# A change to a kernel

A Trainium2 kernel in Tile. Each change is traced through the code before it is run; then its result is given, and at the end why.

## The inputs

From the reference program:

~~~python
D_MODEL = 2048
BATCH = 1
SEQ = 256
DEPTH = 1
RWKV_HEAD_DIM = 64
RWKV_HEADS = (D_MODEL // 2) // RWKV_HEAD_DIM
RWKV_DIM = RWKV_HEADS * RWKV_HEAD_DIM
DECAY_LORA = 64
ICLR_LORA = 64
GATE_LORA = 160
ATTN_HEAD_DIM = 64
ATTN_Q_HEADS = (D_MODEL // 2) // ATTN_HEAD_DIM
ATTN_KV_HEADS = max(1, ATTN_Q_HEADS // 8)
ATTN_GROUP = ATTN_Q_HEADS // ATTN_KV_HEADS
WINDOW = 128
FFN_DIM = 4 * D_MODEL
NORM_EPS = 1e-6
RWKV_GN_EPS = 64e-5
N_BRANCHES = 2
RWKV_COLS = 3 * RWKV_DIM + DECAY_LORA + ICLR_LORA + GATE_LORA
ATTN_Q_COLS = ATTN_Q_HEADS * ATTN_HEAD_DIM
ATTN_KV_COLS = ATTN_KV_HEADS * ATTN_HEAD_DIM
ATTN_COLS = ATTN_Q_COLS + 2 * ATTN_KV_COLS
GATE_COLS = N_BRANCHES * D_MODEL
IN_COLS = RWKV_COLS + ATTN_COLS + GATE_COLS
kernel_name = "hybrid_rwkv7_swa_sink_alibi_block"
_first_inputs = setup_inputs
~~~

The reference program's inputs, by name, type and shape:

~~~text
x: float32 [1, 256, 2048]
c: float32 [1, 2048]
w_ada: float32 [1, 2048, 12288]
b_ada: float32 [1, 12288]
norm1_gain: float32 [1, 2048]
w_in: float32 [1, 2048, 8736]
b_in: float32 [1, 8736]
rwkv_mix: float32 [1, 3360]
rwkv_w0: float32 [1, 1024]
rwkv_w2: float32 [1, 64, 1024]
rwkv_a0: float32 [1, 1024]
rwkv_a2: float32 [1, 64, 1024]
rwkv_g2: float32 [1, 160, 1024]
rwkv_k_k: float32 [1, 1024]
rwkv_k_a: float32 [1, 1024]
rwkv_r_k: float32 [1, 16, 64]
rwkv_ln_w: float32 [1, 1024]
rwkv_ln_b: float32 [1, 1024]
attn_sinks: float32 [1, 16]
w_branch_rwkv: float32 [1, 1024, 2048]
w_branch_attn: float32 [1, 1024, 2048]
w_out: float32 [1, 2048, 2048]
norm2_gain: float32 [1, 2048]
w_up: float32 [1, 2048, 8192]
w_down: float32 [1, 8192, 2048]
final_gain: float32 [2048]
~~~

## The kernel

This version passes the check below. Parts that the changes do not touch are left out, as marked.

~~~python
import math
from contextlib import ExitStack
import numpy as np
import concourse.bass as bass
import concourse.tile as tile
from concourse import mybir
from concourse._compat import with_exitstack
F32 = mybir.dt.float32
F32R = mybir.dt.float32r
AF = mybir.ActivationFunctionType
ALU = mybir.AluOpType
AX = mybir.AxisListType
PSUM = bass.MemoryType.PSUM
P = 128
T = 256
D = 2048
KC = D // P
C = 1024
FFN = 4 * D
HQ = 16
WIN = 128
L = 64
RAWB = 3
RATE_BG = 0.55
RATES = [1.0, 1.25, 1.25, 1.8]
NCH = T // L
NORM_EPS = 1e-6
GN_EPS = 64e-5
KAPPA = -math.exp(-0.5)
O_R, O_K, O_V, O_WD, O_GD = 0, 1024, 2048, 3072, 3200
O_Q, O_AK, O_GR, O_GA = 3360, 4384, 4640, 6688
K_ID, K_BO, K_MT, K_B2, K_LV, K_DI, K_RS, K_ON, K_I16 = 0, 128, 256, 384, 386, 450, 834, 1094, 1222
K_N = 1478
def _constants():
    k = np.zeros((P, K_N), np.float32)
    p = np.arange(P)
    k[:, K_ID:K_ID + P] = np.eye(P)
    k[:, K_BO:K_BO + P] = (p[:, None] // L) == (p[None, :] // L)
    s = (p % L)[:, None]
    t = np.arange(L)[None, :]
    k[:, K_MT:K_MT + L] = t > s
    k[:, K_MT + L:K_MT + 2 * L] = t >= s
    k[:, K_B2:K_B2 + 2] = (p[:, None] // L) == np.arange(2)[None, :]
    tt_, ss_ = s, t
    k[:, K_LV:K_LV + L] = (tt_ // 32 == ss_ // 32) & ((tt_ // 16) % 2 == 1) & ((ss_ // 16) % 2 == 0)
    k[:, K_I16:K_I16 + 256] = np.eye(16).reshape(1, -1)
    q = p[:, None]
    j = np.arange(P)[None, :]
    far = np.float32(1e30)
    own = np.where(q >= j, q - j, far)
# ... lines 51 to 53 left out
    k[:, K_DI + P:K_DI + 2 * P] = np.where((dp >= 0) & (dp < WIN), dp, far)
    rs = np.ones((NCH, L + 1), np.float32)
    rs[:, 0] = 0
    k[:, K_RS:K_RS + NCH * (L + 1)] = rs.reshape(1, -1)
    k[:, K_ON:K_ON + P] = 1.0
    return k
@with_exitstack
def hybrid_block(ctx: ExitStack, tc, x, c, w_ada, b_ada, norm1_gain, w_in, b_in, rwkv_mix, rwkv_w0,
                 rwkv_w2, rwkv_a0, rwkv_a2, rwkv_g2, rwkv_k_k, rwkv_k_a, rwkv_r_k, rwkv_ln_w,
                 rwkv_ln_b, attn_sinks, w_branch_rwkv, w_branch_attn, w_out, norm2_gain, w_up,
                 w_down, final_gain, consts, out):
    nc = tc.nc
    V, S, G, TE = nc.vector, nc.scalar, nc.gpsimd, nc.tensor
    const = ctx.enter_context(tc.tile_pool(name="const", bufs=1))
    wp = ctx.enter_context(tc.tile_pool(name="wp", bufs=2))
    hp = ctx.enter_context(tc.tile_pool(name="hp", bufs=1))
    mm = ctx.enter_context(tc.tile_pool(name="mm", bufs=3, space=PSUM))
    gv = ctx.enter_context(tc.tile_pool(name="gv", bufs=1, space=PSUM))
    ax = ctx.enter_context(tc.tile_pool(name="ax", bufs=4, space=PSUM))
    uid = [0]
    def nm(s):
        uid[0] += 1
        return f"{s}_{uid[0]}"
    def ps_mm():
        return mm.tile([P, 512], F32, tag="mm", name=nm("mm"))
    def ps_ax():
        return ax.tile([P, 512], F32, tag="ax", name=nm("ax"))
    kt = const.tile([P, K_N], F32, name="kt")
    nc.sync.dma_start(kt[:], consts)
    ident = kt[:, K_ID:K_ID + P]
    bones = kt[:, K_BO:K_BO + P]
    ones = kt[:, K_ON:K_ON + P]
    colA = const.tile([P, P], F32, name="colA")
    colB = const.tile([P, 72], F32, name="colB")
    colC = const.tile([P, 96], F32, name="colC")
    cpad = const.tile([P, KC, 32], F32, name="cpad")
    omm = const.tile([P, 27], F32, name="omm")
    bom = const.tile([P, 27], F32, name="bom")
    sc1 = const.tile([P, KC], F32, name="sc1")
    sh1 = const.tile([P, KC], F32, name="sh1")
    sc2 = const.tile([P, KC], F32, name="sc2")
    sh2 = const.tile([P, KC], F32, name="sh2")
    gtc = const.tile([P, 2 * KC], F32, name="gtc")
    kam = const.tile([P, 8], F32, name="kam")
    sinkb = const.tile([P, HQ], F32, name="sinkb")
    A_BR, A_BL, A_BQ, A_BK, A_BG, A_MX, A_ML, A_G1, A_C = 0, 24, 27, 35, 37, 69, 93, 96, 112
    B_W0, B_A0, B_KK, B_KA, B_RK, B_LW, B_LB, B_G2 = 0, 8, 16, 24, 32, 40, 48, 56
    st_ctx = ExitStack()
    st = st_ctx.enter_context(tc.tile_pool(name="st", bufs=1, reuse_waits="tile"))
    rowA = st.tile([P, P], F32, name="rowA")
    rowB = st.tile([P, P], F32, name="rowB")
    rowC = st.tile([96, P], F32, name="rowC")
    G.memset(rowA[:], 0.0)
    G.memset(cpad[:], 0.0)
    def rows(dst, r0, src, n):
        nc.sync.dma_start(dst[r0:r0 + n, :], src.rearrange("(a b) -> a b", b=P))
    rows(rowA, A_C, c, 16)
    rows(rowA, A_G1, norm1_gain, 16)
    xt = st.tile([P, 2, D], F32, name="xt")
    for tb in range(2):
        nc.sync.dma_start(xt[:, tb, :], x[tb * P:(tb + 1) * P, :])
    rows(rowC, 0, b_ada, 96)
    rows(rowA, A_BR, b_in[0:3328], 26)
    nc.sync.dma_start(rowA[26:27, 0:32], b_in[3328:3360].rearrange("(a b) -> a b", a=1))
    rows(rowA, A_BQ, b_in[O_Q:O_Q + 42 * P], 42)
    rows(rowA, A_MX, rwkv_mix[0:3328], 26)
    nc.sync.dma_start(rowA[95:96, 0:32], rwkv_mix[3328:3360].rearrange("(a b) -> a b", a=1))
    for r0, src, n in ((B_W0, rwkv_w0, 8), (B_A0, rwkv_a0, 8), (B_KK, rwkv_k_k, 8),
                       (B_KA, rwkv_k_a, 8), (B_RK, rwkv_r_k, 8), (B_LW, rwkv_ln_w, 8),
                       (B_LB, rwkv_ln_b, 8), (B_G2, norm2_gain, 16)):
        rows(rowB, r0, src, n)
    nc.sync.dma_start(sinkb[:], attn_sinks.rearrange("(a b) -> a b", a=1).broadcast_to([P, HQ]))
    for row, colt, n in ((rowA, colA, P), (rowC, colC, 96), (rowB, colB, 72)):
        pa = ps_ax()
        TE.transpose(pa[:, 0:n], row[0:n, :], kt[0:n, K_ID:K_ID + n])
        V.tensor_copy(colt[:], pa[:, 0:n])
    S.activation(cpad[:, :, 0], colA[:, A_C:A_C + KC], AF.Sigmoid)
    V.tensor_tensor(cpad[:, :, 0], cpad[:, :, 0], colA[:, A_C:A_C + KC], op=ALU.mult)
    V.tensor_scalar(kam[:], colB[:, B_KA:B_KA + 8], -1.0, 1.0, op0=ALU.mult, op1=ALU.add)
    V.tensor_scalar(omm[:], colA[:, A_MX:A_MX + 27], -1.0, 1.0, op0=ALU.mult, op1=ALU.add)
    V.tensor_tensor(bom[:], omm[:], colA[:, 0:27], op=ALU.mult)
    def ada_part(seg, part, dst, gain=None, pool=None):
        col0 = seg * D + part * 512
        pg = gv.tile([P, 512], F32, tag="gv", name=nm("gv"))
        for q in range(4):
            if pool is None:
                t = wp.tile([P, 4, 512], F32, tag="raw", bufs=RAWB, name=nm("ada"))
            else:
                t = pool.tile([P, 4, 512], F32, tag="ada", bufs=4, name=nm("ada"))
            nc.sync.dma_start(t[:], w_ada[q * 512:(q + 1) * 512, col0:col0 + 512]
                              .rearrange("(a p) n -> p a n", p=P))
            for a in range(4):
                TE.matmul(pg[32 * a:32 * a + 32, :], lhsT=cpad[:, 4 * q + a, :], rhs=t[:, a, :],
                          start=(q == 0), stop=(q == 3))
            yield
        acc = wp.tile([P, 512], F32, tag="acc", bufs=1, name=nm("acc"))
        S.copy(acc[:], pg[:])
        ps = ps_ax()
        for j in range(4):
            TE.matmul(ps[:, j:j + 1], lhsT=acc[:, j * P:(j + 1) * P], rhs=ones[:, 0:1], start=True, stop=True)
        o = dst[:, 4 * part:4 * part + 4]
        k0 = seg * KC + 4 * part
        V.tensor_tensor(o, ps[:, 0:4], colC[:, k0:k0 + 4], op=ALU.add)
        if gain is not None:
            V.scalar_tensor_tensor(o, in0=o, scalar=1.0, in1=gain[:, 4 * part:4 * part + 4],
                                   op0=ALU.add, op1=ALU.mult)
    def ada_vec(seg, dst, gain=None):
        for part in range(4):
            yield from ada_part(seg, part, dst, gain)
    def drain(g):
        for _ in g:
            pass
    def rows_of(dst, wide, cols):
        V.tensor_copy(wide[:], cols.unsqueeze(2).broadcast_to([P, KC, P]))
        for j in range(4):
            ps = ps_ax()
            for i in range(4):
                TE.matmul(ps[:, i * P:(i + 1) * P], lhsT=wide[:, 4 * j + i, :], rhs=ident, start=True, stop=True)
            S.copy(dst[:, j * 512:(j + 1) * 512], ps[:])
    bg, side = [], []
    rate = {"bg": 0.0, "side": 0.0}
    owed = {"bg": 0.0, "side": 0.0}
    def advance(queue):
        while queue:
            try:
                next(queue[0])
                return
            except StopIteration:
                queue.pop(0)
    def pulse():
        for n, queue in (("bg", bg), ("side", side)):
            owed[n] += rate[n]
            while owed[n] >= 1.0:
                owed[n] -= 1.0
                advance(queue)
    def finish(queue):
        while queue:
            advance(queue)
    def split(raw, n, width):
        step = max(1, 1024 // width)
        for a in range(0, n, step):
            m = min(step, n - a)
            hi = wp.tile([P, m, width], F32R, tag="whi", bufs=4, name=nm("whi"))
            lo = wp.tile([P, m, width], F32R, tag="wlo", bufs=4, name=nm("wlo"))
            S.copy(hi[:], raw[:, a:a + m, :])
            V.tensor_tensor(lo[:], raw[:, a:a + m, :], hi[:].bitcast(F32), op=ALU.subtract)
            yield a, m, hi, lo
    def feed(ps, w, kblocks, k0, nk, c0, widths, xh, xl):
        width = sum(widths)
        raw = wp.tile([P, nk, width], F32, tag="raw", bufs=RAWB, name=nm("raw"))
        nc.sync.dma_start(raw[:], w.rearrange("(kc p) n -> p kc n", p=P)[:, k0:k0 + nk, c0:c0 + width])
        for a, n, hi, lo in split(raw, nk, width):
            for kk in range(n):
                k = k0 + a + kk
                o = 0
                for j, m in enumerate(widths):
                    for i, (wt, xx) in enumerate(((hi, xh), (hi, xl), (lo, xh))):
                        TE.matmul(ps[0:m, j * T:(j + 1) * T], lhsT=wt[:, kk, o:o + m], rhs=xx[:, k, :],
                                  start=(k == 0 and i == 0 and j == 0), stop=(k == kblocks - 1 and i == 2),
                                  skip_group_check=True)
                    o += m
        pulse()
    def cols_product(w, kblocks, c0, widths, xh, xl):
        ps = ps_mm()
        for k0 in range(0, kblocks, 8):
            feed(ps, w, kblocks, k0, 8, c0, widths, xh, xl)
        return ps
    def rows_product(w, kb0, kblocks, c0, uh, ul):
        pss = [ps_mm(), ps_ax()]
        wv = w.rearrange("(kc p) n -> p kc n", p=P)
        for k0 in range(0, kblocks, 4):
            raw = wp.tile([P, 4, 512], F32, tag="raw", bufs=RAWB, name=nm("raw"))
            nc.sync.dma_start(raw[:], wv[:, kb0 + k0:kb0 + k0 + 4, c0:c0 + 512])
            for a, n, hi, lo in split(raw, 4, 512):
                for kk in range(n):
                    k = k0 + a + kk
                    for tb in range(2):
                        sl = slice(tb * P, (tb + 1) * P)
                        for i, (uu, wt) in enumerate(((uh, hi), (uh, lo), (ul, hi))):
                            TE.matmul(pss[tb][:], lhsT=uu[:, k, sl], rhs=wt[:, kk, :],
                                      start=(k == 0 and i == 0), stop=(k == kblocks - 1 and i == 2))
            pulse()
        return pss
    st_s = st.tile([P, 8], F32, name="st_s")
    sq = st.tile([P, D], F32, name="sq")
    xnT = st.tile([P, KC, T], F32, name="xnT")
    def rstd_of(dst, ss, n, eps):
        V.tensor_scalar(dst, ss, 1.0 / n, eps, op0=ALU.mult, op1=ALU.add)
        S.activation(dst, dst, AF.Sqrt)
        V.reciprocal(dst, dst)
    for tb in range(2):
        S.activation(sq[:], xt[:, tb, :], AF.Square, accum_out=st_s[:, tb:tb + 1])
    rstd_of(st_s[:, 2:4], st_s[:, 0:2], D, NORM_EPS)
    S.activation(xt[:, 0, :], xt[:, 0, :], AF.Copy, scale=st_s[:, 2:3])
    V.tensor_scalar(xt[:, 1, :], xt[:, 1, :], st_s[:, 3:4], None, op0=ALU.mult)
    for k2 in range(KC // 2):
        ps = ps_ax()
        for i in range(2):
            for tb in range(2):
                k = 2 * k2 + i
                TE.transpose(ps[:, i * T + tb * P:i * T + (tb + 1) * P], xt[:, tb, k * P:(k + 1) * P], ident)
        S.copy(xnT[:, 2 * k2:2 * k2 + 2, :].rearrange("p a b -> p (a b)"), ps[:])
    hA = hp.tile([P, KC, T], F32R, tag="hA", name="h_hi")
    hB = hp.tile([P, KC, T], F32R, tag="hB", name="h_lo")
    first = [(O_WD, ps_mm), (O_AK, ps_mm), (O_Q, ps_mm), (O_Q + 256, ps_ax), (O_Q + 512, ps_ax), (O_Q + 768, ps_ax)]
    early = {}
    for part in range(4):
        drain(ada_part(1, part, sc1, colA[:, A_G1:A_G1 + KC], st))
        drain(ada_part(0, part, sh1, None, st))
        for k in range(4 * part, 4 * part + 4):
            V.tensor_scalar(xnT[:, k, :], xnT[:, k, :], sc1[:, k:k + 1], sh1[:, k:k + 1],
                            op0=ALU.mult, op1=ALU.add)
            S.copy(hA[:, k, :], xnT[:, k, :])
            V.tensor_tensor(hB[:, k, :], xnT[:, k, :], hA[:, k, :].bitcast(F32), op=ALU.subtract)
        for c0, mk in first:
            if part == 0:
                early[c0] = mk()
            feed(early[c0], w_in, KC, 4 * part, 4, c0, [P, P], hA, hB)
    st_ctx.close()
    mx_ctx = ExitStack()
    mx = mx_ctx.enter_context(tc.tile_pool(name="mx", bufs=1, reuse_waits="tile"))
    def shifted(dst, ps, m, j):
        mix, om = colA[0:m, A_MX + j:A_MX + j + 1], omm[0:m, j:j + 1]
        S.activation(dst[:, 1:T], ps[:, 1:T], AF.Identity, bias=colA[0:m, j:j + 1], scale=om)
        S.activation(dst[:, 0:1], ps[:, 0:1], AF.Identity, bias=bom[0:m, j:j + 1], scale=om)
        V.scalar_tensor_tensor(dst[:, 1:T], in0=ps[:, 0:T - 1], scalar=mix, in1=dst[:, 1:T],
                               op0=ALU.mult, op1=ALU.add)
    tw = mx.tile([P, T], F32, name="tw")
    sgd = mx.tile([P, T], F32, name="sgd")
    sgd2 = mx.tile([32, T], F32, name="sgd2")
    ps = early[O_WD]
    shifted(tw, ps[:, 0:T], P, 24)
    S.activation(tw[0:L, :], tw[0:L, :], AF.Tanh)
    shifted(sgd, ps[:, T:2 * T], P, 25)
    S.activation(sgd[:], sgd[:], AF.Sigmoid)
    def tl(tag, shape=(T,), bufs=1, dt=F32):
        return mx.tile([P] + list(shape), dt, tag=tag, bufs=bufs, name=nm(tag))
    sgx = tl("sgx", (NCH, L + 1))
    G.memset(sgx[:, :, 0:1], 0.0)
    sbd = [[tl(f"sbd{i}{j}", (P,)) for j in range(2)] for i in range(2)]
    for i in range(2):
        for j in range(2):
            G.memset(sbd[i][j][:], 0.0)
    HS = [slice(0, L), slice(L, 2 * L)]
    def c4(t):
        return t.rearrange("p (c t) -> p c t", c=NCH)
    def chunk(c):
        return slice(c * L, (c + 1) * L)
    def rwkv(ss, inp):
        ar = tl("ar", (2, NCH, 2, L))
        tt = tl("tt", (8, 2, P))
        tok = {n: tl(n, (2, 2, P)) for n in ("vt", "bt", "kt")}
        gT = tl("gT", (2, T))
        bv = tl("bv", (2, T))
        g4 = tl("g4", (2, 8))
        scr = tc.dram_tile([2, 8, L, L], F32, name=nm("scr"))
        for i in range(2):
            b = 2 * ss + i
            rT, kT, vT = inp["r", i], inp["k", i], inp["v", i]
            def col(o):
                return colB[:, o + b:o + b + 1]
            lw = tl("lw", (3, P))
            cl = slice(b * P, (b + 1) * P)
            nc.sync.dma_start(lw[0:L, 0, :], rwkv_w2[:, cl])
            nc.sync.dma_start(lw[L:P, 0, :], rwkv_a2[:, cl])
            nc.sync.dma_start(lw[:, 1, :], rwkv_g2[0:P, cl])
            nc.sync.dma_start(lw[0:32, 2, :], rwkv_g2[P:P + 32, cl])
            p1 = ps_ax()
            TE.matmul(p1[:, 0:T], lhsT=lw[0:L, 0, :], rhs=tw[0:L, :], start=True, stop=True)
            p2 = ps_ax()
            TE.matmul(p2[:, 0:T], lhsT=lw[L:P, 0, :], rhs=tw[L:P, :], start=True, stop=True)
            p3 = ps_ax()
            TE.matmul(p3[:, 0:T], lhsT=lw[:, 1, :], rhs=sgd[:], start=True, stop=False)
            TE.matmul(p3[:, 0:T], lhsT=lw[0:32, 2, :], rhs=sgd2[:], start=False, stop=True)
            S.activation(sgx[:, :, 1:], c4(p1[:, 0:T]), AF.Sigmoid, bias=col(B_W0), scale=1.0)
            aT = tl("aT")
            S.activation(aT[:], p2[:, 0:T], AF.Sigmoid, bias=col(B_A0), scale=1.0)
            S.copy(gT[:, i, :], p3[:, 0:T])
            cs = tl("cs", (NCH, L + 1))
            V.tensor_tensor_scan(cs[:].rearrange("p c t -> p (c t)"), data0=kt[:, K_RS:K_RS + NCH * (L + 1)],
                                 data1=sgx[:].rearrange("p c t -> p (c t)"), initial=0.0, op0=ALU.mult, op1=ALU.add)
            gi = g4[:, i, :]
            V.tensor_copy(gi[:, 0:NCH], cs[:, :, 32])
            V.tensor_tensor(cs[:], cs[:], gi[:, 0:NCH].unsqueeze(2).broadcast_to([P, NCH, L + 1]), op=ALU.subtract)
            eP = tl("eP", (NCH, L + 1))
            S.activation(eP[:], cs[:], AF.Exp, scale=KAPPA)
            eN = tl("eN")
            S.activation(c4(eN[:]), cs[:, :, 1:], AF.Exp, scale=-KAPPA)
            V.tensor_tensor(gi[:, 4:7], cs[:, 0:3, L], gi[:, 1:4], op=ALU.add)
            S.activation(gi[:, 4:7], gi[:, 4:7], AF.Exp, scale=KAPPA)
            kk = tl("kk")
            S.activation(kk[:], kT[:], AF.Square, scale=col(B_KK))
            pn = ps_ax()
            for tb in range(2):
                TE.matmul(pn[:, 2 * tb:2 * tb + 2], lhsT=kk[:, tb * P:(tb + 1) * P], rhs=kt[:, K_B2:K_B2 + 2],
# ... lines 349 to 398 left out
        vt, bt, ktk = tok["vt"], tok["bt"], tok["kt"]
# ... lines 400 to 431 left out
        W = tl("W", (8, L))
# ... lines 433 to 445 left out
        W = tl("W", (8, L))
# ... lines 447 to 460 left out
        for c in range(NCH):
            cp, p = c // 2, c % 2
            R = HS[p]
# ... lines 464 to 507 left out
        for i in range(2):
# ... lines 509 to 531 left out
            V.tensor_tensor(yrl[:, b, :], yo[:], yrh[:, b, :].bitcast(F32), op=ALU.subtract)
    def keyed(ss):
        got = {}
        for name, off, a_b in (("k", O_K, 8), ("r", O_R, 0), ("v", O_V, 16)):
            ps = cols_product(w_in, KC, off + ss * 256, [P, P], hA, hB)
            for i in range(2):
                b = 2 * ss + i
                t = tl(f"in_{name}{i}")
                shifted(t, ps[:, i * T:(i + 1) * T], P, a_b + b)
                got[name, i] = t
        side.append(rwkv(ss, got))
    W3 = 3 * P
    def attention(qb, qT, sT):
        kv = (2 * qb) // 8
        m = tl("m", (20,), 4)
        for hh in range(2):
            hs = slice(hh * L, (hh + 1) * L)
            ps = ps_ax()
            TE.matmul(ps[:, 0:P], lhsT=qT[hs, 0:P], rhs=kd[hs, kv, 0:P], start=True, stop=True)
            TE.matmul(ps[:, P:W3], lhsT=qT[hs, P:T], rhs=kd[hs, kv, :], start=True, stop=True)
            V.scalar_tensor_tensor(sT[:, hh, :], in0=kt[:, K_DI:K_DI + W3],
                                   scalar=-(2.0 ** (-(2 * qb + hh + 1) / 2.0)), in1=ps[:, 0:W3],
                                   op0=ALU.mult, op1=ALU.add)
        yield
        V.tensor_reduce(m[:, 0:2], sT[:, :, 0:P], axis=AX.X, op=ALU.max)
        V.tensor_reduce(m[:, 2:4], sT[:, :, P:W3], axis=AX.X, op=ALU.max)
        sk = sinkb[:, 2 * qb:2 * qb + 2].rearrange("p (o h) -> p o h", o=1).broadcast_to([P, 2, 2])
        def m2(i):
            return m[:, 4 * i:4 * i + 4].rearrange("p (o h) -> p o h", o=2)
        V.tensor_tensor(m2(0), m2(0), sk, op=ALU.max)
        V.tensor_scalar(m[:, 4:8], m[:, 0:4], -1.0, None, op0=ALU.mult)
        V.tensor_tensor(m2(2), sk, m2(0), op=ALU.subtract)
        S.activation(m[:, 8:12], m[:, 8:12], AF.Exp)
        for n in range(2):
            for hh in range(2):
                o = sT[:, hh, 0:P] if n == 0 else sT[:, hh, P:W3]
                i = 2 * n + hh
                S.activation(o, o, AF.Exp, bias=m[:, 4 + i:5 + i], scale=1.0, accum_out=m[:, 12 + i:13 + i])
        V.tensor_tensor(m[:, 12:16], m[:, 12:16], m[:, 8:12], op=ALU.add)
        V.reciprocal(m[:, 16:20], m[:, 12:16])
        for n in range(2):
            for hh in range(2):
                o = sT[:, hh, 0:P] if n == 0 else sT[:, hh, P:W3]
                i = 16 + 2 * n + hh
                V.tensor_scalar(o, o, m[:, i:i + 1], None, op0=ALU.mult)
        yield
        po = ps_ax()
        pTs = tl("dd", (2, W3))
        for hh in range(2):
            pt = ps_ax()
            for kb in range(3):
                TE.transpose(pt[:, kb * P:(kb + 1) * P], sT[:, hh, kb * P:(kb + 1) * P], ident)
            pT = pTs[:, hh, :]
            S.copy(pT, pt[:, 0:W3])
            hs = slice(hh * L, (hh + 1) * L)
            vs = slice(kv * L, (kv + 1) * L)
            TE.matmul(po[hs, 0:P], lhsT=vtok[:, 0, vs], rhs=pT[:, 0:P], start=True, stop=True)
            for kb in range(2):
                TE.matmul(po[hs, P:T], lhsT=vtok[:, kb, vs], rhs=pT[:, (1 + kb) * P:(2 + kb) * P],
                          start=(kb == 0), stop=(kb == 1))
        S.copy(yh[:, qb, :], po[:, 0:T])
        V.tensor_tensor(yl[:, qb, :], po[:, 0:T], yh[:, qb, :].bitcast(F32), op=ALU.subtract)
    def zipped(gens):
        gens = list(gens)
        while gens:
            for g in list(gens):
                try:
                    next(g)
                except StopIteration:
                    gens.remove(g)
            yield
    yh = tl("yh", (8, T), dt=F32R)
    yl = tl("yl", (8, T), dt=F32R)
    kd = tl("vt", (2, T))
    kvf = tl("bt", (2, T))
    vtok = tl("kt", (2, P))
    ps = early[O_AK]
    for i in range(2):
        S.activation(kvf[:, i, :], ps[:, i * T:(i + 1) * T], AF.Identity, bias=colA[:, A_BK + i:A_BK + i + 1], scale=1.0)
    for kv in range(2):
        for hh in range(2):
            G.tensor_copy(kd[HS[hh], kv, :], kvf[HS[kv], 0, :])
    ps = ps_ax()
    for kb in range(2):
        TE.transpose(ps[:, kb * P:(kb + 1) * P], kvf[:, 1, kb * P:(kb + 1) * P], ident)
    S.copy(vtok[:].rearrange("p a b -> p (a b)"), ps[:, 0:2 * P])
    for q2 in range(4):
        ps = early[O_Q + q2 * 256]
        qT = tl(("gT", "bv")[q2 % 2], (2, T))
        for i in range(2):
            bq = A_BQ + 2 * q2 + i
            V.tensor_scalar(qT[:, i, :], ps[:, i * T:(i + 1) * T], colA[:, bq:bq + 1], 0.125,
                            op0=ALU.add, op1=ALU.mult)
        def pair(q2=q2, qT=qT):
            sT = tl("tt", (2, 2, W3))
            yield from zipped([attention(2 * q2 + i, qT[:, i], sT[:, i]) for i in range(2)])
        side.append(pair())
    bg.append(ada_vec(2, gtc[:, 0:KC]))
    bg.append(ada_vec(4, sc2, colB[:, B_G2:B_G2 + KC]))
    bg.append(ada_vec(3, sh2))
    ma = tl("ma", (KC, T))
    def flat(t, g=0):
        return t[:, 2 * g:2 * g + 2, :].rearrange("p a b -> p (a b)")
    def gate(o_g, a_b, g):
        ps = cols_product(w_in, KC, o_g + g * 256, [P, P], hA, hB)
        t = tl("gr", (2, T), 8)
        for i in range(2):
            bc = a_b + 2 * g + i
            S.activation(t[:, i, :], ps[:, i * T:(i + 1) * T], AF.Sigmoid, bias=colA[:, bc:bc + 1], scale=1.0)
        return t
    rate["bg"] = RATE_BG
    rate["side"] = RATES[0]
    ps = cols_product(w_in, KC, O_WD + 256, [32], hA, hB)
    shifted(sgd2, ps[0:32, 0:T], 32, 26)
    S.activation(sgd2[:], sgd2[:], AF.Sigmoid)
    keyed(0)
    gas = [gate(O_GA, A_BG + 16, g) for g in range(4)]
    for g in range(8):
        ps = cols_product(w_branch_attn, 8, g * 256, [P, P], yh, yl)
        if g < 4:
            V.tensor_tensor(flat(ma, g), ps[:], flat(gas[g]), op=ALU.mult)
        else:
            S.copy(flat(ma, g), ps[:])
    yrh = tl("yh", (8, T), dt=F32R)
    yrl = tl("yl", (8, T), dt=F32R)
    rate["side"] = RATES[1]
    keyed(1)
    for g in range(4, 8):
        t = gate(O_GA, A_BG + 16, g)
        V.tensor_tensor(flat(ma, g), flat(ma, g), flat(t), op=ALU.mult)
    keyed(2)
    rate["side"] = RATES[2]
    grs = [gate(O_GR, A_BG, g) for g in range(4)]
    keyed(3)
    rate["side"] = RATES[3]
    grs += [gate(O_GR, A_BG, g) for g in range(4, 8)]
    print("side left", len(side))
    finish(side)
    mhi = hp.tile([P, KC, T], F32R, tag="hA", name="m_hi")
    mlo = hp.tile([P, KC, T], F32R, tag="hB", name="m_lo")
    for g in range(8):
        ps = cols_product(w_branch_rwkv, 8, g * 256, [P, P], yrh, yrl)
        o = flat(grs[g])
        V.tensor_tensor(o, ps[:], o, op=ALU.mult)
        V.tensor_tensor(o, o, flat(ma, g), op=ALU.add)
        S.copy(flat(mhi, g), o)
        V.tensor_tensor(flat(mlo, g), o, flat(mhi, g).bitcast(F32), op=ALU.subtract)
    mx_ctx.close()
    ml = ctx.enter_context(tc.tile_pool(name="ml", bufs=1, reuse_waits="tile"))
    x1 = ml.tile([P, 2, D], F32, name="x1")
    for tb in range(2):
        nc.sync.dma_start(x1[:, tb, :], x[tb * P:(tb + 1) * P, :])
    acc = ml.tile([P, 2, D], F32, name="accd")
    x1T = ml.tile([P, KC, T], F32, tag="ug", bufs=2, name="x1T")
    wide = ml.tile([P, KC, P], F32, tag="fg", name="wide1")
    gt1 = ml.tile([P, D], F32, tag="gt", name="gt1")
    rows_of(gt1, wide, gtc[:, 0:KC])
    ss2 = ml.tile([P, 16], F32, name="ss2")
    for cg in range(4):
        pss = rows_product(w_out, 0, KC, cg * 512, mhi, mlo)
        print('bg left', len(bg)) if cg == 3 else None
        cs_ = slice(cg * 512, (cg + 1) * 512)
        for tb in range(2):
            t = ml.tile([P, 512], F32, tag="tt", bufs=2, name=nm("tt"))
            V.tensor_tensor(t[:], pss[tb][:], gt1[:, cs_], op=ALU.mult)
            V.tensor_tensor(x1[:, tb, cs_], x1[:, tb, cs_], t[:], op=ALU.add)
            S.activation(t[:], x1[:, tb, cs_], AF.Square, accum_out=ss2[:, tb * 4 + cg:tb * 4 + cg + 1])
        for k2 in range(2):
            ps = ps_ax()
            for i in range(2):
                k = cg * 4 + k2 * 2 + i
                for tb in range(2):
                    TE.transpose(ps[:, i * T + tb * P:i * T + (tb + 1) * P], x1[:, tb, k * P:(k + 1) * P], ident)
            k = cg * 4 + k2 * 2
            S.copy(x1T[:, k:k + 2, :].rearrange("p a b -> p (a b)"), ps[:])
    finish(bg)
    V.tensor_reduce(ss2[:, 8:10], ss2[:, 0:8].rearrange("p (a b) -> p a b", a=2), axis=AX.X, op=ALU.add)
    rstd_of(ss2[:, 10:12], ss2[:, 8:10], D, NORM_EPS)
    rb = ml.tile([P, 2, P], F32, name="rb")
    S.copy(rb[:], ss2[:, 10:12].unsqueeze(2).broadcast_to([P, 2, P]))
    ps = ps_ax()
    for tb in range(2):
        TE.matmul(ps[:, tb * P:(tb + 1) * P], lhsT=rb[:, tb, :], rhs=ident, start=True, stop=True)
    rbc = ml.tile([P, T], F32, name="rbc")
    S.copy(rbc[:], ps[:, 0:T])
    hA = hp.tile([P, KC, T], F32R, tag="hA", name="h2_hi")
    hB = hp.tile([P, KC, T], F32R, tag="hB", name="h2_lo")
    for k in range(KC):
        V.scalar_tensor_tensor(x1T[:, k, :], in0=x1T[:, k, :], scalar=sc2[:, k:k + 1], in1=rbc[:],
                               op0=ALU.mult, op1=ALU.mult)
        S.activation(hA[:, k, :], x1T[:, k, :], AF.Identity, bias=sh2[:, k:k + 1], scale=1.0)
        V.scalar_tensor_tensor(hB[:, k, :], in0=x1T[:, k, :], scalar=sh2[:, k:k + 1],
                               in1=hA[:, k, :].bitcast(F32), op0=ALU.add, op1=ALU.subtract)
    bg.append(ada_vec(5, gtc[:, KC:]))
    rate['bg'] = 0.4
    NG = 8
    def up(g):
        u = ml.tile([P, 2, 8, T], F32R, tag="ug", bufs=2, name=nm("u"))
        for c2 in range(4):
            ps = cols_product(w_up, KC, g * 1024 + c2 * 256, [P, P], hA, hB)
            t = ml.tile([P, 512], F32, tag="tt", bufs=2, name=nm("tt"))
            uh = u[:, 0, 2 * c2:2 * c2 + 2, :].rearrange("p a b -> p (a b)")
            ul = u[:, 1, 2 * c2:2 * c2 + 2, :].rearrange("p a b -> p (a b)")
            S.activation(t[:], ps[:], AF.Relu)
            V.tensor_tensor(t[:], t[:], t[:], op=ALU.mult)
            S.copy(uh, t[:])
            V.tensor_tensor(ul, t[:], uh.bitcast(F32), op=ALU.subtract)
        return u
    def down(g, u):
        for cg in range(4):
            cs_ = slice(cg * 512, (cg + 1) * 512)
            pss = rows_product(w_down, g * 8, 8, cg * 512, u[:, 0], u[:, 1])
            for tb in range(2):
# ... lines 745 to 748 left out
                if g == NG - 1:
# ... lines 750 to 752 left out
                    t = ml.tile([P, 512], F32, tag="tt", bufs=2, name=nm("tt"))
# ... lines 754 to 756 left out
    for g in range(NG):
        nxt = up(g + 1) if g + 1 < NG else None
        if g == NG - 2:
            finish(bg)
            wide = ml.tile([P, KC, P], F32, tag="fg", name="wide2")
            gt2 = ml.tile([P, D], F32, tag="gt", name="gt2")
            rows_of(gt2, wide, gtc[:, KC:])
            fg = ml.tile([P, D], F32, tag="fg", name="fg")
# ... lines 765 to 769 left out
    for tb in range(2):
# ... lines 771 to 777 left out
_INS = ['x', 'c', 'w_ada', 'b_ada', 'norm1_gain', 'w_in', 'b_in', 'rwkv_mix', 'rwkv_w0', 'rwkv_w2',
# ... lines 779 to 781 left out
def kernel(**inputs):
# ... lines 783 to 786 left out
    for name in _INS:
# ... lines 788 to 794 left out
        args.append(nc.dram_tensor(f"in_{name}_dram", a.shape, mybir.dt.from_np(a.dtype), kind="ExternalInput").ap())
    k = _constants()
    arrays["consts_dram"] = k
    args.append(nc.dram_tensor("consts_dram", k.shape, F32, kind="ExternalInput").ap())
    args.append(nc.dram_tensor("out_0_dram", (T, D), F32, kind="ExternalOutput").ap())
# ... lines 800 to 804 left out
~~~

## The check

Each version is built for the chip and then run in the instruction-level simulator with its race detector on. The run must end, and the outputs must be finite and agree with the reference within bounds. A version can fail by a data race, a semaphore race, a deadlock, NaN or inf, wrong values, a read of memory that it has not written, or a refusal by the build. The simulator fills memory that was never written with NaN and refuses most reads of bytes that still belong to an earlier tile. Tile gives a tile its slot at its first write; tiles of one tag take their slots in the order in which the code first writes them, while other ready work may be reordered; a deadlock over slots is found when the kernel is built. The race detector takes semaphore waits and drains, with what follows from them, as order. Queue order serves between TensorE's matmuls and transposes, except in the row-tile case below; on another engine it does not order a compute instruction's write after an earlier compute instruction's read, whatever the distance. It also counts as data races, when nothing orders them, two engines on one PSUM bank and 32-partition quadrant, reads included; two matmuls from different row tiles of one tiling mode into one bank and quadrant; and two Pool instructions in which different Q7 cores both read or both write the same 16 partitions, the cores being counted from each operand's start partition. A wait on an engine's compute instruction covers its earlier compute instructions. Most reads of SBUF or PSUM bytes last written under another tensor's name are refused, padding included.

## Change 1, to the kernel above

~~~diff
--- before.py
+++ after.py
@@ -21,8 +21,10 @@
 WIN = 128
 L = 64
 RAWB = 3
-RATE_BG = 0.55
-RATES = [1.0, 1.25, 1.25, 1.8]
+RATE_BG = 0.6
+RATE_ADA = 1.0
+NGA = 8
+RATES = [2.1, 1.4, 2.2]
 NCH = T // L
 NORM_EPS = 1e-6
 GN_EPS = 64e-5
@@ -67,8 +69,7 @@
     const = ctx.enter_context(tc.tile_pool(name="const", bufs=1))
     wp = ctx.enter_context(tc.tile_pool(name="wp", bufs=2))
     hp = ctx.enter_context(tc.tile_pool(name="hp", bufs=1))
-    mm = ctx.enter_context(tc.tile_pool(name="mm", bufs=3, space=PSUM))
-    gv = ctx.enter_context(tc.tile_pool(name="gv", bufs=1, space=PSUM))
+    mm = ctx.enter_context(tc.tile_pool(name="mm", bufs=4, space=PSUM))
     ax = ctx.enter_context(tc.tile_pool(name="ax", bufs=4, space=PSUM))
     uid = [0]
     def nm(s):
@@ -98,20 +99,22 @@
     sinkb = const.tile([P, HQ], F32, name="sinkb")
     A_BR, A_BL, A_BQ, A_BK, A_BG, A_MX, A_ML, A_G1, A_C = 0, 24, 27, 35, 37, 69, 93, 96, 112
     B_W0, B_A0, B_KK, B_KA, B_RK, B_LW, B_LB, B_G2 = 0, 8, 16, 24, 32, 40, 48, 56
-    st_ctx = ExitStack()
-    st = st_ctx.enter_context(tc.tile_pool(name="st", bufs=1, reuse_waits="tile"))
-    rowA = st.tile([P, P], F32, name="rowA")
-    rowB = st.tile([P, P], F32, name="rowB")
-    rowC = st.tile([96, P], F32, name="rowC")
+    mx_ctx = ExitStack()
+    mx = mx_ctx.enter_context(tc.tile_pool(name="mx", bufs=1, reuse_waits="tile"))
+    def tl(tag, shape=(T,), bufs=1, dt=F32):
+        return mx.tile([P] + list(shape), dt, tag=tag, bufs=bufs, name=nm(tag))
+    rowA = tl("vt", (P,))
+    rowB = tl("bt", (P,))
+    rowC = tl("kt", (P,))
     G.memset(rowA[:], 0.0)
     G.memset(cpad[:], 0.0)
     def rows(dst, r0, src, n):
         nc.sync.dma_start(dst[r0:r0 + n, :], src.rearrange("(a b) -> a b", b=P))
     rows(rowA, A_C, c, 16)
     rows(rowA, A_G1, norm1_gain, 16)
-    xt = st.tile([P, 2, D], F32, name="xt")
+    xt = [tl(n, (D,)) for n in ("yh", "yl")]
     for tb in range(2):
-        nc.sync.dma_start(xt[:, tb, :], x[tb * P:(tb + 1) * P, :])
+        nc.sync.dma_start(xt[tb][:], x[tb * P:(tb + 1) * P, :])
     rows(rowC, 0, b_ada, 96)
     rows(rowA, A_BR, b_in[0:3328], 26)
     nc.sync.dma_start(rowA[26:27, 0:32], b_in[3328:3360].rearrange("(a b) -> a b", a=1))
@@ -132,34 +135,46 @@
     V.tensor_scalar(kam[:], colB[:, B_KA:B_KA + 8], -1.0, 1.0, op0=ALU.mult, op1=ALU.add)
     V.tensor_scalar(omm[:], colA[:, A_MX:A_MX + 27], -1.0, 1.0, op0=ALU.mult, op1=ALU.add)
     V.tensor_tensor(bom[:], omm[:], colA[:, 0:27], op=ALU.mult)
-    def ada_part(seg, part, dst, gain=None, pool=None):
-        col0 = seg * D + part * 512
-        pg = gv.tile([P, 512], F32, tag="gv", name=nm("gv"))
+    def ada_sum(acc, n, dst, c0, seg, gain):
+        ps = ps_ax()
+        for j in range(n):
+            TE.matmul(ps[:, j:j + 1], lhsT=acc[:, j * P:(j + 1) * P], rhs=ones[:, 0:1], start=True, stop=True)
+        o = dst[:, c0:c0 + n]
+        V.tensor_tensor(o, ps[:, 0:n], colC[:, seg * KC + c0:seg * KC + c0 + n], op=ALU.add)
+        if gain is not None:
+            V.scalar_tensor_tensor(o, in0=o, scalar=1.0, in1=gain[:, c0:c0 + n], op0=ALU.add, op1=ALU.mult)
+    def ada_tile(seg, part, q):
+        t = wp.tile([P, 4, 512], F32, tag="raw", bufs=RAWB, name=nm("ada"))
+        nc.sync.dma_start(t[:], w_ada[q * 512:(q + 1) * 512, seg * D + part * 512:seg * D + (part + 1) * 512]
+                          .rearrange("(a p) n -> p a n", p=P))
+        return t
+    def ada_pe(seg, part, dst, gain):
+        pg = ps_ax()
         for q in range(4):
-            if pool is None:
-                t = wp.tile([P, 4, 512], F32, tag="raw", bufs=RAWB, name=nm("ada"))
-            else:
-                t = pool.tile([P, 4, 512], F32, tag="ada", bufs=4, name=nm("ada"))
-            nc.sync.dma_start(t[:], w_ada[q * 512:(q + 1) * 512, col0:col0 + 512]
-                              .rearrange("(a p) n -> p a n", p=P))
+            t = ada_tile(seg, part, q)
             for a in range(4):
                 TE.matmul(pg[32 * a:32 * a + 32, :], lhsT=cpad[:, 4 * q + a, :], rhs=t[:, a, :],
                           start=(q == 0), stop=(q == 3))
             yield
-        acc = wp.tile([P, 512], F32, tag="acc", bufs=1, name=nm("acc"))
+        acc = wp.tile([P, 512], F32, tag="acc", bufs=2, name=nm("acc"))
         S.copy(acc[:], pg[:])
-        ps = ps_ax()
-        for j in range(4):
-            TE.matmul(ps[:, j:j + 1], lhsT=acc[:, j * P:(j + 1) * P], rhs=ones[:, 0:1], start=True, stop=True)
-        o = dst[:, 4 * part:4 * part + 4]
-        k0 = seg * KC + 4 * part
-        V.tensor_tensor(o, ps[:, 0:4], colC[:, k0:k0 + 4], op=ALU.add)
-        if gain is not None:
-            V.scalar_tensor_tensor(o, in0=o, scalar=1.0, in1=gain[:, 4 * part:4 * part + 4],
-                                   op0=ALU.add, op1=ALU.mult)
+        ada_sum(acc, 4, dst, 4 * part, seg, gain)
+    def ada_dve(seg, part, dst, gain):
+        acc = wp.tile([P, 512], F32, tag="acc", bufs=2, name=nm("acc"))
+        for q in range(4):
+            t = ada_tile(seg, part, q)
+            for a in range(4):
+                ck = cpad[:, 4 * q + a, 0:1]
+                if q == 0 and a == 0:
+                    V.tensor_scalar(acc[:], t[:, a, :], ck, None, op0=ALU.mult)
+                else:
+                    V.scalar_tensor_tensor(acc[:], in0=t[:, a, :], scalar=ck, in1=acc[:],
+                                           op0=ALU.mult, op1=ALU.add)
+            yield
+        ada_sum(acc, 4, dst, 4 * part, seg, gain)
     def ada_vec(seg, dst, gain=None):
         for part in range(4):
-            yield from ada_part(seg, part, dst, gain)
+            yield from ada_dve(seg, part, dst, gain)
     def drain(g):
         for _ in g:
             pass
@@ -198,25 +213,25 @@
             S.copy(hi[:], raw[:, a:a + m, :])
             V.tensor_tensor(lo[:], raw[:, a:a + m, :], hi[:].bitcast(F32), op=ALU.subtract)
             yield a, m, hi, lo
-    def feed(ps, w, kblocks, k0, nk, c0, widths, xh, xl):
-        width = sum(widths)
+    def feed(w, k0, nk, c0, blocks, xh, xl, begin, end):
+        width = sum(m for _, _, m in blocks)
         raw = wp.tile([P, nk, width], F32, tag="raw", bufs=RAWB, name=nm("raw"))
         nc.sync.dma_start(raw[:], w.rearrange("(kc p) n -> p kc n", p=P)[:, k0:k0 + nk, c0:c0 + width])
         for a, n, hi, lo in split(raw, nk, width):
             for kk in range(n):
                 k = k0 + a + kk
                 o = 0
-                for j, m in enumerate(widths):
+                for ps, j, m in blocks:
                     for i, (wt, xx) in enumerate(((hi, xh), (hi, xl), (lo, xh))):
                         TE.matmul(ps[0:m, j * T:(j + 1) * T], lhsT=wt[:, kk, o:o + m], rhs=xx[:, k, :],
-                                  start=(k == 0 and i == 0 and j == 0), stop=(k == kblocks - 1 and i == 2),
+                                  start=(k == begin and i == 0 and j == 0), stop=(k == end and i == 2),
                                   skip_group_check=True)
                     o += m
         pulse()
     def cols_product(w, kblocks, c0, widths, xh, xl):
         ps = ps_mm()
         for k0 in range(0, kblocks, 8):
-            feed(ps, w, kblocks, k0, 8, c0, widths, xh, xl)
+            feed(w, k0, 8, c0, [(ps, j, m) for j, m in enumerate(widths)], xh, xl, 0, kblocks - 1)
         return ps
     def rows_product(w, kb0, kblocks, c0, uh, ul):
         pss = [ps_mm(), ps_ax()]
@@ -234,44 +249,68 @@
                                       start=(k == 0 and i == 0), stop=(k == kblocks - 1 and i == 2))
             pulse()
         return pss
-    st_s = st.tile([P, 8], F32, name="st_s")
-    sq = st.tile([P, D], F32, name="sq")
-    xnT = st.tile([P, KC, T], F32, name="xnT")
+    st_s = tl("m", (20,), 4)
+    sq = tl("tt", (D,))
+    xnT = [tl("gr", (2, T), 8) for _ in range(KC // 2)]
     def rstd_of(dst, ss, n, eps):
         V.tensor_scalar(dst, ss, 1.0 / n, eps, op0=ALU.mult, op1=ALU.add)
         S.activation(dst, dst, AF.Sqrt)
         V.reciprocal(dst, dst)
     for tb in range(2):
-        S.activation(sq[:], xt[:, tb, :], AF.Square, accum_out=st_s[:, tb:tb + 1])
+        S.activation(sq[:], xt[tb][:], AF.Square, accum_out=st_s[:, tb:tb + 1])
     rstd_of(st_s[:, 2:4], st_s[:, 0:2], D, NORM_EPS)
-    S.activation(xt[:, 0, :], xt[:, 0, :], AF.Copy, scale=st_s[:, 2:3])
-    V.tensor_scalar(xt[:, 1, :], xt[:, 1, :], st_s[:, 3:4], None, op0=ALU.mult)
+    S.activation(xt[0][:], xt[0][:], AF.Copy, scale=st_s[:, 2:3])
+    V.tensor_scalar(xt[1][:], xt[1][:], st_s[:, 3:4], None, op0=ALU.mult)
     for k2 in range(KC // 2):
         ps = ps_ax()
         for i in range(2):
             for tb in range(2):
                 k = 2 * k2 + i
-                TE.transpose(ps[:, i * T + tb * P:i * T + (tb + 1) * P], xt[:, tb, k * P:(k + 1) * P], ident)
-        S.copy(xnT[:, 2 * k2:2 * k2 + 2, :].rearrange("p a b -> p (a b)"), ps[:])
+                TE.transpose(ps[:, i * T + tb * P:i * T + (tb + 1) * P], xt[tb][:, k * P:(k + 1) * P], ident)
+        S.copy(xnT[k2][:].rearrange("p a b -> p (a b)"), ps[:])
     hA = hp.tile([P, KC, T], F32R, tag="hA", name="h_hi")
     hB = hp.tile([P, KC, T], F32R, tag="hB", name="h_lo")
-    first = [(O_WD, ps_mm), (O_AK, ps_mm), (O_Q, ps_mm), (O_Q + 256, ps_ax), (O_Q + 512, ps_ax), (O_Q + 768, ps_ax)]
-    early = {}
+    ma = tl("ma", (KC, T))
+    def flat(t, g=0):
+        return t[:, 2 * g:2 * g + 2, :].rearrange("p a b -> p (a b)")
+    def modulated(part):
+        gemv = ada_pe if part == 0 else ada_dve
+        yield from gemv(1, part, sc1, colA[:, A_G1:A_G1 + KC])
+        yield from gemv(0, part, sh1, None)
+        for k in range(4 * part, 4 * part + 4):
+            t = xnT[k // 2][:, k % 2, :]
+            V.tensor_scalar(t, t, sc1[:, k:k + 1], sh1[:, k:k + 1], op0=ALU.mult, op1=ALU.add)
+            S.copy(hA[:, k, :], t)
+            V.tensor_tensor(hB[:, k, :], t, hA[:, k, :].bitcast(F32), op=ALU.subtract)
+    e_l, e_k = ps_mm(), ps_mm()
+    e_q = [ps_mm(), ps_ax(), ps_ax(), ps_ax()]
+    drain(modulated(0))
     for part in range(4):
-        drain(ada_part(1, part, sc1, colA[:, A_G1:A_G1 + KC], st))
-        drain(ada_part(0, part, sh1, None, st))
-        for k in range(4 * part, 4 * part + 4):
-            V.tensor_scalar(xnT[:, k, :], xnT[:, k, :], sc1[:, k:k + 1], sh1[:, k:k + 1],
-                            op0=ALU.mult, op1=ALU.add)
-            S.copy(hA[:, k, :], xnT[:, k, :])
-            V.tensor_tensor(hB[:, k, :], xnT[:, k, :], hA[:, k, :].bitcast(F32), op=ALU.subtract)
-        for c0, mk in first:
-            if part == 0:
-                early[c0] = mk()
-            feed(early[c0], w_in, KC, 4 * part, 4, c0, [P, P], hA, hB)
-    st_ctx.close()
-    mx_ctx = ExitStack()
-    mx = mx_ctx.enter_context(tc.tile_pool(name="mx", bufs=1, reuse_waits="tile"))
+        k0 = 4 * part
+        if part < 3:
+            bg.append(modulated(part + 1))
+            rate["bg"] = RATE_ADA
+        feed(w_in, k0, 4, O_WD, [(e_l, 0, P), (e_l, 1, P)], hA, hB, 0, KC - 1)
+        feed(w_in, k0, 4, O_AK, [(e_k, 0, P), (e_k, 1, P)], hA, hB, 0, KC - 1)
+        for q in range(2):
+            feed(w_in, k0, 4, O_Q + 512 * q, [(e_q[2 * q + a], j, P) for a in range(2) for j in range(2)],
+                 hA, hB, 0, KC - 1)
+        for g in range(0, NGA, 2):
+            ps = [ps_mm(), ps_ax()]
+            feed(w_in, k0, 4, O_GA + 256 * g, [(ps[a], j, P) for a in range(2) for j in range(2)],
+                 hA, hB, k0, k0 + 3)
+            for a in range(2):
+                o = flat(ma, g + a)
+                if part == 0:
+                    S.copy(o, ps[a][:])
+                else:
+                    V.tensor_tensor(o, ps[a][:], o, op=ALU.add)
+                if part == 3:
+                    for j in range(2):
+                        bc = A_BG + 16 + 2 * (g + a) + j
+                        o = ma[:, 2 * (g + a) + j, :]
+                        S.activation(o, o, AF.Sigmoid, bias=colA[:, bc:bc + 1], scale=1.0)
+        finish(bg)
     def shifted(dst, ps, m, j):
         mix, om = colA[0:m, A_MX + j:A_MX + j + 1], omm[0:m, j:j + 1]
         S.activation(dst[:, 1:T], ps[:, 1:T], AF.Identity, bias=colA[0:m, j:j + 1], scale=om)
@@ -281,13 +320,11 @@
     tw = mx.tile([P, T], F32, name="tw")
     sgd = mx.tile([P, T], F32, name="sgd")
     sgd2 = mx.tile([32, T], F32, name="sgd2")
-    ps = early[O_WD]
+    ps = e_l
     shifted(tw, ps[:, 0:T], P, 24)
     S.activation(tw[0:L, :], tw[0:L, :], AF.Tanh)
     shifted(sgd, ps[:, T:2 * T], P, 25)
     S.activation(sgd[:], sgd[:], AF.Sigmoid)
-    def tl(tag, shape=(T,), bufs=1, dt=F32):
-        return mx.tile([P] + list(shape), dt, tag=tag, bufs=bufs, name=nm(tag))
     sgx = tl("sgx", (NCH, L + 1))
     G.memset(sgx[:, :, 0:1], 0.0)
     sbd = [[tl(f"sbd{i}{j}", (P,)) for j in range(2)] for i in range(2)]
@@ -605,7 +642,7 @@
     kd = tl("vt", (2, T))
     kvf = tl("bt", (2, T))
     vtok = tl("kt", (2, P))
-    ps = early[O_AK]
+    ps = e_k
     for i in range(2):
         S.activation(kvf[:, i, :], ps[:, i * T:(i + 1) * T], AF.Identity, bias=colA[:, A_BK + i:A_BK + i + 1], scale=1.0)
     for kv in range(2):
@@ -616,7 +653,7 @@
         TE.transpose(ps[:, kb * P:(kb + 1) * P], kvf[:, 1, kb * P:(kb + 1) * P], ident)
     S.copy(vtok[:].rearrange("p a b -> p (a b)"), ps[:, 0:2 * P])
     for q2 in range(4):
-        ps = early[O_Q + q2 * 256]
+        ps = e_q[q2]
         qT = tl(("gT", "bv")[q2 % 2], (2, T))
         for i in range(2):
             bq = A_BQ + 2 * q2 + i
@@ -629,9 +666,6 @@
     bg.append(ada_vec(2, gtc[:, 0:KC]))
     bg.append(ada_vec(4, sc2, colB[:, B_G2:B_G2 + KC]))
     bg.append(ada_vec(3, sh2))
-    ma = tl("ma", (KC, T))
-    def flat(t, g=0):
-        return t[:, 2 * g:2 * g + 2, :].rearrange("p a b -> p (a b)")
     def gate(o_g, a_b, g):
         ps = cols_product(w_in, KC, o_g + g * 256, [P, P], hA, hB)
         t = tl("gr", (2, T), 8)
@@ -645,25 +679,21 @@
     shifted(sgd2, ps[0:32, 0:T], 32, 26)
     S.activation(sgd2[:], sgd2[:], AF.Sigmoid)
     keyed(0)
-    gas = [gate(O_GA, A_BG + 16, g) for g in range(4)]
+    for g in range(NGA, 8):
+        t = gate(O_GA, A_BG + 16, g)
+        G.tensor_copy(flat(ma, g), flat(t))
+    rate["side"] = RATES[1]
     for g in range(8):
         ps = cols_product(w_branch_attn, 8, g * 256, [P, P], yh, yl)
-        if g < 4:
-            V.tensor_tensor(flat(ma, g), ps[:], flat(gas[g]), op=ALU.mult)
-        else:
-            S.copy(flat(ma, g), ps[:])
+        V.tensor_tensor(flat(ma, g), ps[:], flat(ma, g), op=ALU.mult)
     yrh = tl("yh", (8, T), dt=F32R)
     yrl = tl("yl", (8, T), dt=F32R)
-    rate["side"] = RATES[1]
     keyed(1)
-    for g in range(4, 8):
-        t = gate(O_GA, A_BG + 16, g)
-        V.tensor_tensor(flat(ma, g), flat(ma, g), flat(t), op=ALU.mult)
+    grs = [gate(O_GR, A_BG, g) for g in range(2)]
     keyed(2)
+    grs += [gate(O_GR, A_BG, g) for g in range(2, 4)]
+    keyed(3)
     rate["side"] = RATES[2]
-    grs = [gate(O_GR, A_BG, g) for g in range(4)]
-    keyed(3)
-    rate["side"] = RATES[3]
     grs += [gate(O_GR, A_BG, g) for g in range(4, 8)]
     print("side left", len(side))
     finish(side)
~~~

### Trace

1. The diff, hunk by hunk.
 - Constants: `RATE_ADA`, `NGA = 8`, three `RATES`.
 - PSUM: tag `mm` goes to 4 bufs and `gv` is gone, so 4 + 4 banks.
 - Pool `st` is removed and `mx` opened first. `rowA/B/C` take tags `vt/bt/kt`, and `xt` takes `yh`, `yl`.
 - `ada_part` is split into `ada_sum`, `ada_tile`, `ada_pe` (bank in `ax`) and `ada_dve` (Vector); `acc` gets 2 bufs.
 - `feed` takes `(ps, j, m)` blocks with `begin`/`end`.
 - `st_s`, `sq`, `xnT` use tags `m`, `tt`, `gr`. `ma` comes early. A new part loop adds attention-gate partial sums.
 - `early[...]` becomes `e_l`, `e_k`, `e_q`. The branch loop multiplies into `ma`, and gate, `keyed` and rate order changes.

2. Slot sizes. `vt`, `bt`, `kt` already hold 2048 B, and the rows need 512. `yh`/`yl` hold 8·256·4 = 8192 B, equal to `(D,)`. `tt` is 8·2·128·4 = 8192, equal to `sq`. `gr` has 8 slots of 2048 B for 8 `xnT` tiles. `st_s` has 20 columns and uses 0:4.

3. Are unwritten bytes read? `rowA` is memset whole. `rowB` is transposed at 0:72 and written by 7·8+16 = 72 rows. `rowC` now has 128 partitions but `row[0:n]` reads 96, all from `b_ada`. `sq` is only written. `xt[tb]` is fully loaded. Of the later tiles on these tags, `kd`, `kvf`, `vtok`, `yh` and `sT` are printed with writes under their own names before their reads.

4. SBUF. const is about 9840 B. wp is 24576 + 16384 + 16384 + 4096 = 61440, and hp is 32768. The printed mx tags sum to about 96240: `ma`, `gr` and the `yh`/`yl` pair at 16384 each, `tt` 8192, `vt/bt/kt` 6144, inputs 6144, the rest smaller. The sum is about 200288 against roughly 212992. Tiles in the omitted lines of `rwkv` are not countable. The only growth is 2048 B, from `acc`; `st` was never open beside `mx`. The ml phase is 104048 + about 88200, which fits.

5. Is the Vector GEMV the same sum? `ada_dve` forms acc[p,n] = Σ_k c[128k+p]·w[128k+p,n], with k = 4q+a; `ada_tile` rows are q·512 + a·128 + p. `ck = cpad[:, 4 * q + a, 0:1]` is the silu column, a [P,1] F32 scalar. The first trip (q=0, a=0) writes `acc` with `tensor_scalar`; the other 15 accumulate in place, elementwise. `ada_sum` then sums partitions with `ones`. In `ada_pe` only rows 0, 32, 64, 96 are nonzero and the same ones product sums them. Both SBUF inputs start at partition 0, so the quadrant hang does not arise.

6. `feed` flags. Gate g=0, part 1: begin = 4, end = 7. At k=4, (ps0, j=0, i=0) starts and clears the bank's bits. (ps0, j=1) has no start and finds clear bits, so it overwrites; ps1 does the same. The Trainium skill's PSUM page states that a matmul without first_mm overwrites where the bit is clear. Later trips add. `e_*` start only at k=0 and end at k=15. Each has its own bank, so no other start clears its partial sums.

7. Columns. The block offset `o` runs 0, 128, 256, 384, matching 2a+j. Last gate load: 6688 + 1536 + 512 = 8736 = IN_COLS (3360+1280+4096). `e_q[2q+a]` gets O_Q + 512q + 256a, matching `e_q[q2]`. Bias `A_BG + 16 + 2*(g+a) + j` equals the index in `gate`. `raw` is 4·512·4 = 8192 B, and the split step is 2, giving 4096 B.

8. Partial gates. Part 0 does `S.copy(o, ps[a][:])`; parts 1 to 3 add with one PSUM input; part 3 applies Sigmoid after the last add. The branch loop gives branch × gate for all eight groups. With `NGA = 8` the `G.tensor_copy` loop is empty.

9. Is hA ready for each part? `modulated(0)` is drained. `modulated(part+1)` needs 9 `next` calls: eight pulses occur per part (2 + 2 + 4 feeds) at rate 1.0, then `finish(bg)` runs the last. So k = 4(part+1)..+3 is written before the next feed. Part 3 pulses on an empty queue, and `advance` returns.

10. Can `ax` run out? `e_q[1..3]` hold three slots and the gate's `ps[1]` the fourth. Pulse 5 falls inside the g=0 feed and traces `ada_sum`, whose `ps_ax` is a fifth tile, before the readers of `ps[1]`. Does that cycle? All matmuls of `ps[1]` are already traced. Its reader (`S.copy`, or the Vector add) needs only `ps[1]` and `ma`, so it is ready work that may overtake the waiting matmul. The slot frees, `ada_sum` runs, then g=2. Its operand `acc` holds one slot while the shift vector takes the other; `raw` tiles drain through Vector ops. No edge returns.

11. `mm`: `e_l`, `e_k`, `e_q[0]` plus one gate bank make 4, each gate bank freed by its readers. Afterwards `qT` for q2=2 waits on `gT` held by pair 0, and `qT` for q2=3 on `bv` held by pair 1, so `e_q[2]` and `e_q[3]` keep two `ax` banks. Two remain for pair 0, which needs `po` and `pt` together. The second `pt` of an attention can follow the first one's copy, and `po` finishes without the next attention. These demands are also the ones before the change.

12. Are all pairs traced before `yh` is read? Each pair gives three zipped yields, so 12 advances. Pulses before the branch loop: 2 + 6 = 8, at 2.1 gives 16. Pulse 6 reaches 12. Done, so all eight blocks of `yh`/`yl` are written.

13. Does `rwkv(0)` touch `yrh` before `yrh = tl(...)`? It is appended after pulse 8 with owed near 0.8. Eight branch pulses at 1.4 give a total near 12.0, so 11 or 12 advances. The version before: 24 pulses at 1.0, 4 of the last 16 for pairs, 12 for `rwkv(0)`. The number is not exceeded, so the name is bound in time.

14. Input tiles `in_*` with bufs=1: keyed(2) starts near advance 26 (29 before), keyed(3) near 40 (47 before). If an rwkv still has untraced reads of its inputs, the new `shifted` writes wait for them. Those reads need `ax` slots and mx tags, while the waiting side holds `mm`, `raw`, `whi` and `wlo`. Printed rwkv lines use none of these; the omitted lines cannot be checked. The reads can overtake.

15. `gr` gives eight gates in eight slots after `xnT` is dead, with g in order 0..7. Background: 58 pulses at 0.6 give 34 advances before `rows_of(gt1, ...)`, and ada_vec(2) needs 17. `finish(bg)` precedes `sc2`/`sh2` use and, later, `gt2`. In `rows_product`, `ada_sum` meets one live `pss[1]`, so slots remain.

16. Weighing: no fault found. The riskiest new access is the `ada_sum` bank inside a gate feed with `ax` full; `S.copy(o, ps[a][:])`, or the Vector add in later parts, frees it without depending on it. Residual risks are omitted mx tiles against 2 KiB of growth, and slot order in unseen rwkv lines. The forecast is a pass.

Verdict before the run: it passes the check (chance of passing: 83 in 100).

### Result

The version passed the check.

## Why change 1 passed

A near version read memory that it had not written, or went out of bounds:

~~~text
RuntimeError: Attempt to read data for sbuf tensor yh_265_2239 (id: 230) accessed memory that's potentially conflicting with
  - yh_4_95 (line 105, id: 23)
~~~

From that version to this one:

~~~diff
--- before.py
+++ after.py
@@ -25,5 +25,5 @@
 RATE_ADA = 1.0
 NGA = 8
-RATES = [1.0, 1.25, 1.25, 1.8]
+RATES = [2.1, 1.4, 2.2]
 NCH = T // L
 NORM_EPS = 1e-6
@@ -683,4 +683,5 @@
         t = gate(O_GA, A_BG + 16, g)
         G.tensor_copy(flat(ma, g), flat(t))
+    rate["side"] = RATES[1]
     for g in range(8):
         ps = cols_product(w_branch_attn, 8, g * 256, [P, P], yh, yl)
@@ -688,12 +689,10 @@
     yrh = tl("yh", (8, T), dt=F32R)
     yrl = tl("yl", (8, T), dt=F32R)
-    rate["side"] = RATES[1]
     keyed(1)
     grs = [gate(O_GR, A_BG, g) for g in range(2)]
     keyed(2)
-    rate["side"] = RATES[2]
     grs += [gate(O_GR, A_BG, g) for g in range(2, 4)]
     keyed(3)
-    rate["side"] = RATES[3]
+    rate["side"] = RATES[2]
     grs += [gate(O_GR, A_BG, g) for g in range(4, 8)]
     print("side left", len(side))
~~~

The riskiest place is when the attention pairs are traced against the first read of `yh`. Four pairs give three yields each, so `yh`/`yl` are whole after 12 advances.

Before the branch loop there are only 8 pulses: 2 from the `[32]` product and 6 from `keyed(0)`. With `NGA = 8` no gate product adds any. At `RATES[0]` = 2.1 the sixth pulse reaches 12 (floor of 12.6).

The near version had 1.0 there, hence 8 advances: pairs 0 and 1 complete, pair 2 after two stages. Blocks 4 to 7 were unwritten when the first `cols_product(w_branch_attn, 8, ...)` traced matmuls over `xx[:, k, :]` for all eight k. The message fits: `yh_4_95` is the first `xt` tile (the fourth `nm` name), and `yh_265_2239`, the later tile on that tag, was read where those bytes were still `xt`'s. That these are blocks 4 to 7 is counted, not named by the message.

The old kernel was safe at 1.0 because the four `gas` gates added 8 pulses, 16 in all. The deciding rule, refusal of bytes last written under another tile's name, comes from the check and the message. The 12 advances come from the code.

The trace in hindsight. The forecast was right. Step 12 decided it: 8 pulses at 2.1, with 12 advances needed and met at pulse 6. It did not say that 1.0 would fail, which the near run shows. The pass settles the doubts of steps 10 and 11 over `ax` and `mm` slots for this build, and those of steps 4 and 14 over space and slot order, which rested partly on left-out `rwkv` lines. Step 13 (11 or 12 advances, 12 before) needs no yield count from the left-out lines of `rwkv`: it compares with the earlier kernel, which passed with 12. None of this is shown on a chip: not run.

To carry over. When a change removes products that pulse a queue of generators, recount the pulses before the first read of what those generators write, and compare pulses times rate with the yields needed.
